# A change to a kernel

A Trainium2 kernel in raw Bass. Each change is traced through the code before it is run; then its result is given, and at the end why.

## The inputs

From the reference program:

~~~python
D_MODEL = 2048
BATCH = 1
SEQ = 256
DEPTH = 1
DEC_BATCH = 8
DEC_SEQ = 8
PAST_LEN = 2048
PAGE_SIZE = 128
N_META = 16
MIX_WIDTH = D_MODEL
GLA_WIDTH = MIX_WIDTH // 2
GLA_HEADS = 4
GLA_DV = GLA_WIDTH // GLA_HEADS
GLA_DK = GLA_DV // 2
GLA_KEY_WIDTH = GLA_HEADS * GLA_DK
GLA_RANK = 16
GLA_GATE_NORM = 16.0
GLA_CHUNK = 64
S5_WIDTH = MIX_WIDTH - GLA_WIDTH
S5_GROUP = 16
S5_GROUPS = S5_WIDTH // S5_GROUP
S5_STATE = 64
N_GROUPS = 4
EXPERTS_PER_GROUP = 8
N_EXPERTS = N_GROUPS * EXPERTS_PER_GROUP
EXPERT_HIDDEN = D_MODEL // 4
TOP_K = 2
EXPERT_BLOCK = 128
EPS = 1e-6
IN_COLS = 2 * GLA_KEY_WIDTH + 2 * GLA_WIDTH + GLA_RANK + S5_WIDTH
kernel_name = 'hymba_gla_s5_hmoe_step'
~~~

The reference program's inputs, by name, type and shape:

~~~text
x_prompt: float32 [1, 256, 2048]
x_sample: float32 [8, 8, 2048]
state_gla: float32 [1, 8, 4, 128, 256]
state_s5_re: float32 [1, 8, 64, 64]
state_s5_im: float32 [1, 8, 64, 64]
meta: float32 [16, 2048]
g_mix: float32 [1, 2048]
w_in: float32 [1, 2048, 4112]
w_gk2: float32 [1, 16, 512]
b_gk: float32 [1, 512]
g_gla: float32 [1, 4, 256]
lam_re: float32 [1, 64, 64]
lam_im: float32 [1, 64, 64]
log_dt: float32 [1, 64]
s5_b_re: float32 [1, 64, 64, 16]
s5_b_im: float32 [1, 64, 64, 16]
s5_c_re: float32 [1, 64, 16, 64]
s5_c_im: float32 [1, 64, 16, 64]
d_skip: float32 [1, 64, 16]
w_glu: float32 [1, 1024, 1024]
b_glu: float32 [1, 1024]
w_out: float32 [1, 2048, 2048]
g_ffn: float32 [1, 2048]
w_rg: float32 [1, 2048, 4]
b_rg: float32 [1, 4]
w_re: float32 [1, 4, 2048, 8]
b_re: float32 [1, 4, 8]
w_gate: float32 [1, 32, 2048, 512]
w_up: float32 [1, 32, 2048, 512]
w_down: float32 [1, 32, 512, 2048]
g_final: float32 [2048]
~~~

## The kernel

This version passes the check below. Parts that the changes do not touch are left out, as marked.

~~~python
import math
from contextlib import ExitStack
import concourse.bass as bass
from concourse import mybir
F32 = mybir.dt.float32
I32 = mybir.dt.int32
U32 = mybir.dt.uint32
BF16 = mybir.dt.bfloat16
ALU = mybir.AluOpType
ACT = mybir.ActivationFunctionType
AX = mybir.AxisListType
D = 2048
KT = D // 128
N_META, SEQ, NSEQ, DSEQ = 16, 256, 8, 8
NPRE = N_META + SEQ
NS = NSEQ * DSEQ
T = NPRE + NS
TO = SEQ + NS
# ... lines 19 to 27 left out
CL = 32
# ... lines 29 to 32 left out
SPC = CL // DSEQ
NG, EPG, NE, HID = 4, 8, 32, 512
CAP = 32
EPR = 4
SLOTS = EPR * CAP
NA = 2 * TO
NOVF = (NA - 1) // (CAP + 1)
NROUND = NE // EPR
# ... lines 41 to 74 left out
    def sync(self):
        if self.n:
            self.eng.wait_ge(self.sem, self.n)
class Region:
    def __init__(self, arena, start, size):
        self.arena, self.at, self.end = arena, start, start + size
    def take(self, *shape, parts=128):
        n = int(math.prod(shape))
        a = self.arena[0:parts, self.at:self.at + n]
        self.at += n
        assert self.at <= self.end, (self.at, self.end)
        if len(shape) == 1:
            return a
        names = "abcd"[:len(shape)]
        return a.rearrange(f"p ({' '.join(names)}) -> p {' '.join(names)}", **dict(zip(names[1:], shape[1:])))
# ... lines 90 to 94 left out
def build(nc, A):
    ctx = ExitStack()
    with ctx:
        def sem(name):
            return ctx.enter_context(nc.semaphore(name))
        arena = ctx.enter_context(nc.sbuf_tensor("arena", [128, ARENA], F32))
        ps = ctx.enter_context(nc.psum_tensor("ps", [128, 8, 512], F32))
# ... lines 102 to 122 left out
        rT = ra.take(8, TO)
# ... lines 124 to 129 left out
        glu_t = [Region(arena, ra.at - 384, 384).take(TO), Region(arena, at_g - T, T).take(TO)]
        xr = arena[0:XT_ROWS, at_v:at_v + 3 * D].rearrange("p (t d) -> p t d", t=3)
# ... lines 132 to 146 left out
        Psel = r.take(3, SLOTS)
        slot = r.take(SLOTS)
        destf = r.take(3, 2)
        toki = r.take(3).bitcast(I32)
        rowid = r.take(1).bitcast(I32)
        fold, slotL = r.take(128), r.take(128)
        Psel2 = Region(arena, r.at, 384).take(3, SLOTS)
        hsel, gfinX = r.take(512), r.take(512)
        xrow0 = Region(arena, at_c + D, D).take(D)
# ... lines 156 to 162 stand in the diff
        GUs = r.take(HID)
        Hs = r.take(4, CAP)
        HT = r.take(4, CAP)
        xrow = r.take(D)
        diag = Region(arena, r.at - D, D).take(3, 4, 128)
        rt = Region(arena, at_b + SIZE_B - 1024, 1024)
        mixT = Region(arena, at_c, SIZE_C).take(16, TO)
        r = Region(arena, at_c, SIZE_C)
        Os = r.take(D)
        slotB, ewtB = r.take(2, TO), r.take(2, TO)
        Wh, Wsel = r.take(2, TO), r.take(TO)
        row_scale, tok = r.take(128), r.take(3, 2)
        r = Region(arena, at_c, 8 * TO)
# ... lines 176 to 179 left out
        r = Region(arena, at_c + 8 * TO, 8 * TO)
# ... lines 181 to 185 left out
        r = Region(arena, at_c + 8 * TO, 512)
# ... lines 187 to 194 left out
        zT = r.take(8, TO)
        at_S = r.at
        S = r.take(H, DV)
# ... lines 198 to 213 left out
        hrow = Region(arena, at_d, 6144).take(3, D)
        hn = Region(arena, at_d + 6144, 6144).take(3, D)
# ... lines 216 to 229 left out
        at_x2 = r.at
        Hp = [r.take(2, 4, NCK + 1) for _ in range(2)]
        dec = [r.take(4, NCK) for _ in range(2)]
        KT_ = r.take(128)
        r = Region(arena, at_x2, 2688)
        Kexp = r.take(SPC, 128)
        Vn = [r.take(DV) for _ in range(2)]
        gT = gmix
# ... lines 238 to 243 stand in the diff
        r = Region(arena, at_x + 128, 128)
        br, ssp, hss = r.take(NL), r.take(3, 8), r.take(8)
        hT = [Region(arena, at_x2 + 2 * TO * b, 2 * TO).take(2, TO) for b in range(2)]
        r = rt
        ewt = r.take(3, 2)
        slotp = r.take(1)
        slotpi = r.take(1).bitcast(I32)
        ovexp = r.take(EPR * NOP).bitcast(I32)
# ... lines 252 to 256 left out
        sloti = r.take(SLOTS).bitcast(I32)
        r = Region(arena, at_b + D + 2 * TO, KT * SLOTS - 2 * TO)
# ... lines 259 to 269 left out
        logT = Region(arena, at_b + D, 2 * TO).take(2, TO, parts=NL)
        r = Region(arena, at_b + D + KT * SLOTS, HID + 4 * CAP + 4 * CAP)
        ovcmp = r.take(EPR * NOP, NE)
        ovf = r.take(EPR * NOP)
        hjunk = Region(arena, at_x2 + 4 * TO, 256).take(256)
# ... lines 275 to 357 left out
        piece_loaded = [sem(f"piece_loaded{i}") for i in range(12)]
# ... lines 359 to 370 left out
        out_a, out_b = sem("out_a"), sem("out_b")
        diag_ready = sem("diag_ready")
        spread_done = sem("spread_done")
        wstep, whalf, wsel_ready = sem("wstep"), sem("whalf"), sem("wsel_ready")
        sc_done = sem("sc_done")
        sc_added = sem("sc_added")
# ... lines 377 to 384 left out
        gains_spread, gfin_ready = sem("gains_spread"), sem("gfin_ready")
# ... lines 386 to 399 left out
        TR = [128, 128, 64]
# ... lines 401 to 419 left out
        def _(sp):
# ... lines 421 to 489 left out
            def expert_weights(e, first, pieces, fine=False):
                step = 1 if fine else 2
                for j in pieces[::step]:
# ... lines 493 to 501 left out
                    sp.dma_start(arena[:, 2048 * j:2048 * (j + step)],
                                 src[bass.ds(e, 1), :, 2048 * at:2048 * (at + step)].rearrange("e p n -> (e p) n"))\
                        .then_inc(piece_loaded[j], 16)
# ... lines 505 to 509 left out
            def store_rows(c):
                cols = slice(256 * c, 256 * c + 256)
# ... lines 512 to 514 left out
                sp.dma_start(hn_rows[SEQ:TO, cols], hrow[0:NS, 2, cols]).then_inc(hn_stored, 16)
            for i in range(2, 8):
# ... lines 517 to 522 left out
                if i == 6:
# ... lines 524 to 526 left out
                    sp.wait_ge(piece_loaded[8], 16)
                    sp.wait_ge(piece_loaded[10], 16)
                    down = A["w_down"][0, 1].rearrange("(p k) n -> p (k n)", k=4)
                    sp.dma_start(arena[:, at_d + 6144:at_d + 6144 + 4096], down[:, 0:4096]).then_inc(piece_loaded[8], 16)
                    sp.dma_start(next_down[2], down[:, 4096:6144]).then_inc(piece_loaded[10], 16)
# ... lines 532 to 535 left out
            sp.dma_start(next_down[3], A["w_down"][0, 1].rearrange("(p k) n -> p (k n)", k=4)[:, 6144:8192])\
                .then_inc(piece_loaded[11], 16)
            sp.wait_ge(piece_loaded[2], 16)
            sp.dma_start(next_first[1], A["w_up"][0, 1].rearrange("(p k) n -> p (k n)", k=KT)[:, 0:2048])\
                .then_inc(piece_loaded[2], 16)
            sp.wait_ge(logits_done, 1)
            sp.wait_ge(h_ss, 24)
            sp.wait_ge(piece_loaded[0], 16)
            sp.dma_start(next_first[0], A["w_gate"][0, 1].rearrange("(p k) n -> p (k n)", k=KT)[:, 0:2048])\
                .then_inc(piece_loaded[0], 16)
            expert_weights(1, 1, [1, 3, 4, 6, 5, 7], True)
            sp.wait_ge(piece_loaded[0], 32)
            sp.wait_ge(piece_loaded[2], 32)
# ... lines 549 to 551 left out
            sp.wait_ge(piece_loaded[8], 32)
            sp.wait_ge(piece_loaded[10], 32)
            expert_weights(2, 1, [8, 9, 10, 11])
            with sp.Fori(3, NE - EPR) as e:
# ... lines 556 to 558 left out
            with sp.If(n_over > 0):
                with sp.Fori(0, NOP) as o:
                    for i in range(EPR):
                        e = sp.value_load(ovexp[0:1, bass.ds(EPR * o + i, 1)], min_val=0, max_val=NE - 1)
                        expert_weights(e, EPR * o + (NE - EPR + i), range(12))
                sp.nop()
            for i in range(EPR):
# ... lines 566 to 571 stand in the diff
            sp.wait_ge(y_scattered, 32)
        @block.gpsimd
        def _(pool):
            gp = nc.gpsimd
            st = Steps(pool, pool_steps)
            def keep(ap, pattern, base, mult, count=masks_made):
# ... lines 578 to 773 left out
            st(gp.iota(sloti, pattern=[[1, SLOTS]], base=0, channel_multiplier=0))
# ... lines 775 to 784 left out
            st(gp.tensor_copy(slotp, slotpi))
# ... lines 786 to 788 left out
            for x in range(2):
                st(gp.tensor_tensor(fold2[:, x], ident[:, 2 * CAP * x:2 * CAP * x + CAP],
                                    ident[:, 2 * CAP * x + CAP:2 * CAP * x + 2 * CAP], ALU.add))
            st(gp.tensor_copy(slotL.rearrange("p (x s) -> p x s", x=4), bc(sloti[:, SLOTS - CAP:SLOTS].unsqueeze(1), 1, 4)))
            st(gp.tensor_scalar(slotq, slotp, float(SLOTS * (NROUND - 1)), None, ALU.add))
            st(gp.tensor_tensor(x4h, hmask, iota32[:, 0:EPR], ALU.mult))
            st.sync()
            st(gp.tensor_scalar(slotL, slotL, float(SLOTS * (NROUND - 1)), None, ALU.add))
            st(gp.tensor_tensor(fold.rearrange("p (x s) -> p x s", x=4), bc(fold2[:, 0:1], 1, 4), bc(fold2[:, 1:2], 1, 4),
                                ALU.add))
# ... lines 799 to 804 stand in the diff
            pool.wait_ge(h_ss, 24)
            pool.wait_ge(gains_loaded, 3 * 16)
            for x in range(4):
                pool.dma_start(gfinX[CAP * x:CAP * x + CAP], A["g_final"][512 * x:512 * x + 512]
                               .rearrange("(a d) -> a d", a=1).broadcast_to([CAP, 512])).then_inc(gains_loaded, 16)
# ... lines 810 to 812 left out
            pool.indirect_dma_start(out=xrow0, out_offset=None, in_=hn_rows,
                                    in_offset=bass.IndirectOffsetOnAxis(ap=rowid, axis=0),
                                    bounds_check=TO - 1, oob_is_err=False).then_inc(rows_loaded, 16)
            pool.wait_ge(spread_done, 2)
            gp.memset(xrow, 0.0).then_inc(xrow_cleared, 1)
            pool.wait_ge(xrow_cleared, 2)
            for m in range(1, NROUND):
# ... lines 820 to 822 left out
                pool.indirect_dma_start(out=xrow, out_offset=None, in_=hn_rows,
                                        in_offset=bass.IndirectOffsetOnAxis(ap=rowid, axis=0),
                                        bounds_check=TO - 1, oob_is_err=False).then_inc(rows_loaded, 16)
# ... lines 826 to 835 left out
        def _(act):
# ... lines 837 to 848 left out
            sc.activation(prm[:, LR:LDT + 1, :], ps[:, 4, 0:3 * NJ].rearrange("p (a j) -> p a j", a=3), ACT.Copy)\
# ... lines 850 to 853 left out
            def square(t):
# ... lines 855 to 857 left out
                ejunk = arena[0:XT_ROWS, D * (t % 2):D * (t % 2) + D]
# ... lines 859 to 868 left out
            sc.activation(MAG4, pr(X), ACT.Exp, scale=float(LC)).then_inc(trig_ready, 1)
            sc.activation(pr(SI), pr(R_), ACT.Sin).then_inc(trig_ready, 1)
            sc.activation(pr(CO), pr(CARG), ACT.Sin).then_inc(trig_ready, 1)
            def copy_states():
                act.wait_ge(prm_turned, 2)
                sc.activation(dR, ps[:, 4, 5 * NJ:6 * NJ], ACT.Copy).then_inc(vec_ready, 1)
                sc.activation(vecs, ps[:, 4, 3 * NJ:3 * NJ + 20], ACT.Copy).then_inc(vec_ready, 1)
                sc.activation(gT2, ps[:, 4, 3 * NJ + 20:3 * NJ + 36], ACT.Copy).then_inc(vec_ready, 1)
                act.wait_ge(xn_turned, 12)
                sc.activation(h0.rearrange("p r b j -> p (r b j)"), ps[:, 7, :], ACT.Copy).then_inc(h0_ready, 1)
            def copy_c():
                for i in range(4):
                    act.wait_ge(pad_turned, i + 1)
                    out = CT[:, i // 2, 4 * (i % 2):4 * (i % 2) + 4, :].rearrange("p c x -> p (c x)")
                    sc.activation(out, ps[:, CB[i], :], ACT.Copy).then_inc(ct_ready, 1)
# ... lines 884 to 890 left out
            def decay(c):
# ... lines 892 to 896 left out
                for q in range(4):
                    j = 4 * c + q
                    sc.activation(dec[c % 2][:, q], s5mask, ACT.Copy, scale=MAG4[:, j:j + 1]).then_inc(dec_ready, 1)
            def keep_last(c):
# ... lines 901 to 907 left out
                for r_ in range(2):
                    sc.activation(hp[:, r_, :, NPC:NCK:DSEQ // LC],
                                  h0[:, r_, :, 4 * c:4 * c + 4].rearrange("p s q -> p q s"), ACT.Copy).then_inc(hl_saved, 1)
# ... lines 911 to 917 left out
            def evacuate(p):
# ... lines 919 to 928 left out
                elif kind == "a":
                    act.wait_ge(xn_turned, 12)
                    sc.activation(aT, src, ACT.Copy).then_inc(proj_read, 1)
# ... lines 932 to 952 left out
                elif kind == "r":
                    sc.activation(rT[:, i, :], src[:, 0:TO], ACT.Silu).then_inc(proj_read, 1)
                else:
                    if i >= 2:
                        act.wait_ge(mix_s5, i - 1)
                    sc.activation(glu_t[i % 2], src[:, 0:TO], ACT.Sigmoid, bias=bglu[:, i:i + 1]).then_inc(proj_read, 1)
# ... lines 959 to 975 left out
            def copy_v(c):
# ... lines 977 to 979 left out
                sc.activation(Vn[c % 2], ps[:, 4, 0:DV], ACT.Copy).then_inc(v_copied, 1)
            def read_o(c):
                if c >= 1:
                    act.wait_ge(o_done, c)
                    st(sc.activation(junk, ps[:, 6, 0:DV], ACT.Square, accum_out=gss[:, c - 1:c]))
                    sc.activation(o_all[:, c - 1, :], ps[:, 6, 0:DV], ACT.Copy).then_inc(o_read, 1)
            def scale_o(chunks):
                for c in chunks:
                    sc.activation(o_all[:, c, :], o_all[:, c, :], ACT.Copy, scale=gss[:, 16 + c:17 + c]).then_inc(o_scaled, 1)
# ... lines 989 to 1025 left out
            for i in range(2):
                act.wait_ge(hl_turned, i + 1)
                sc.activation(hlT[:, 3 * i:3 * i + 3, :], ps[:, 2 + i, 0:384].rearrange("p (a b) -> p a b", b=128),
                              ACT.Copy).then_inc(hl_copied, 1)
            load_table(ACT.Sqrt)
            act.wait_ge(stores, 6 * 16)
            for i in range(8):
                for t in range(3):
# ... lines 1034 to 1036 left out
                    sc.activation(hjunk[0:TR[t]], hrow[0:TR[t], t, 256 * i:256 * i + 256], ACT.Square,
                                  accum_out=ssp[0:TR[t], t, i:i + 1]).then_inc(h_ss, 1)
                for k in range(2):
                    act.wait_ge(hn_turned, 2 * i + k + 1)
                    sc.activation(hT[i % 2][:, k, :], ps[:, 2 + k, 0:TO], ACT.Copy).then_inc(hnT_ready, 1)
            act.wait_ge(logits_done, 1)
            sc.activation(logT[:, 1], ps[64:64 + NL, 7, 0:TO], ACT.Copy).then_inc(logitsT_ready, 1)
            act.wait_ge(h_rstd, 1)
            sc.activation(hss[:, 0:3], hss[:, 0:3], ACT.Sqrt).then_inc(h_rstd, 1)
            def scale_h(t):
                sc.activation(hn[0:TR[t], t, :], hrow[0:TR[t], t, :], ACT.Copy, scale=tok[0:TR[t], t, 1:2])\
                  .then_inc(hn_ready, 1)
            load_table(ACT.Exp)
            for i in range(2):
# ... lines 1051 to 1057 stand in the diff
                act.wait_ge(gu_turned, n + 1)
                sc.activation(Hs, gate_up(i)[:, :, 0, :], ACT.Silu).then_inc(silu_ready, 1)
                if last:
                    return
                first = isinstance(m, int) and m == 0
# ... lines 1063 to 1068 stand in the diff
                    for x in range(2):
                        sc.activation(Os[CAP * i_:CAP * i_ + CAP, 512 * x:512 * x + 512],
                                      ps[CAP * x:CAP * x + CAP, 6 + i_ % 2, :], ACT.Copy).then_inc(out_a, 1)
            def copy_gains(quarters):
                for x in quarters:
                    act.wait_ge(gains_spread, x + 1)
                    sc.activation(gfin[:, 512 * x:512 * x + 512], ps[:, 2 + x % 2, :], ACT.Copy).then_inc(gfin_ready, 1)
            load_table(ACT.Silu)
            expert(0, 0, 0)
            expert(0, 1, None)
# ... lines 1079 to 1081 left out
            expert(0, 2, None)
            expert(0, 3, 1)
            with act.Fori(1, NROUND - 1) as m:
                expert(m, 0, None)
                expert(m, 1, None)
                expert(m, 2, None)
                expert(m, 3, m + 1)
            n_over = act.value_load(novf[0:1, 0:1], min_val=0, max_val=NOP)
            with act.If(n_over > 0):
                with act.Fori(0, NOP) as o:
                    expert(o + (NROUND - 1), 0, o + (NROUND - 1))
                    for i in range(1, EPR):
                        expert(o + (NROUND - 1), i, None)
                act.nop()
            def token_root(t):
                act.wait_ge(last_added, 2 * (t + 1))
                sc.activation(hn[0:TR[t], t, :], hrow[0:TR[t], t, :], ACT.Square, accum_out=ssum[0:TR[t], 8 + t:9 + t])\
                  .then_inc(fin_rstd[t], 1)
                act.wait_ge(fin_ss[t], 1)
# ... lines 1101 to 1110 stand in the diff
            load_table(ACT.Silu)
            act.wait_ge(hsel_done, 1)
            sc.activation(hsel, ps[:, 6, :], ACT.Copy).then_inc(hsel_copied, 1)
# ... lines 1114 to 1120 stand in the diff
        @block.vector
        def _(dve):
            ve = nc.vector
            st = Steps(dve, dve_steps)
            def mean(t):
                v = xss[0:XT_ROWS, t:t + 1]
                dve.wait_ge(xn_sq, t + 1)
                ve.tensor_scalar(v, v, 1.0 / D, EPS, ALU.mult, ALU.add).then_inc(xn_rstd, 1)
# ... lines 1129 to 1180 left out
            for r_ in range(2):
# ... lines 1182 to 1186 left out
                for g2 in range(2):
                    half = slice(64 * g2, 64 * g2 + 64)
                    st(ve.tensor_tensor(padv[half, :, g2, :], ta[half], tc[half], ALU.subtract if r_ == 0 else ALU.add))
            def powers_b(c):
                js = slice(4 * c, 4 * c + 4)
# ... lines 1192 to 1224 left out
            def copy_kernel(c):
                dve.wait_ge(pad_turned, 4 + 2 * c + 1)
                ve.tensor_copy(KT_, ps[:, YB[c % 2], TO:TO + 128]).then_inc(bu_read, 1)
# ... lines 1228 to 1371 left out
            def add_states(c, which=None):
                sample = c >= NCP
                for s_ in which or range(SPC if sample else 1):
                    dve.wait_ge(st_done, st_count(c) + (4 * (s_ // 2) + 3 + s_ % 2 if sample else 2))
                    for h_ in range(H):
                        b_, at = state_bank(c, s_, h_)
# ... lines 1378 to 1437 left out
            ve.tensor_scalar(hss[:, 0:3], hss[:, 0:3], 1.0 / D, EPS, ALU.mult, ALU.add).then_inc(h_rstd, 1)
            dve.wait_ge(logitsT_ready, 1)
            ve.tensor_tensor(logT[:, 0], logT[:, 1], ps[0:NL, 7, 0:TO], ALU.add).then_inc(logitsT_ready, 1)
# ... lines 1441 to 1490 left out
            st(ve.scalar_tensor_tensor(out=u2[4], in0=u2[2], scalar=float(NO_ROW), in1=u2[3], op0=ALU.mult, op1=ALU.add))
            st.sync()
            for t in range(3):
                ve.tensor_scalar(Psel2[:, t], slot, u2[4][:, t, 0:1], None, ALU.is_equal).then_inc(p_half, 1)
            for t in range(3):
                dve.wait_ge(p_half, t + 1)
                ve.scalar_tensor_tensor(out=Psel[:, t], in0=slot, scalar=u2[4][:, t, 1:2], in1=Psel2[:, t],
                                        op0=ALU.is_equal, op1=ALU.add).then_inc(p_ready, 1)
            st(ve.tensor_copy(cnt, ps[:, 4, 3 * NE:4 * NE]))
            st.sync()
            st(ve.tensor_scalar(t32[0], cnt, 1.0, 1.0 / CAP, ALU.max, ALU.mult))
            st.sync()
            st(ve.tensor_scalar(t32[1], t32[0], -(CAP + 1) / (2.0 * CAP), MAGIC, ALU.add, ALU.add))
# ... lines 1504 to 1515 left out
            ve.tensor_scalar(rowid, ps[:, 1, 0:1], -1.0, float(NO_ROW), ALU.mult, ALU.add).then_inc(row_known, 1)
# ... lines 1517 to 1528 left out
            st(ve.tensor_scalar(u2[1], u2[1], float(NE - 1), float(CAP), ALU.add, ALU.mult))
# ... lines 1530 to 1536 left out
            st(ve.tensor_tensor(ovcmp[0:1], bc(ovc[0:1, :].unsqueeze(1), 1, EPR * NOP),
                                bc(iota32[0:1, 0:EPR * NOP].unsqueeze(2), 2, NE), ALU.is_le))
            st.sync()
            st(ve.tensor_reduce(ovf[0:1], ovcmp[0:1], AX.X, ALU.add))
            st(ve.tensor_scalar(ov[0:1, 0:1], ovc[0:1, NE - 1:NE], 0.0, float(NOP), ALU.is_gt, ALU.mult))
            st.sync()
            st(ve.tensor_scalar(ovf[0:1], ovf[0:1], float(NE - 1), None, ALU.min))
# ... lines 1544 to 1548 left out
            def to_diagonals():
                for t in range(3):
                    for k in range(4):
                        src = (destf, ewt)[k // 2][0:TR[t], t, k % 2:k % 2 + 1]
                        ve.tensor_scalar(diag[0:TR[t], t, k, 0:TR[t]], ident[0:TR[t], 0:TR[t]], src, None, ALU.mult)\
                            .then_inc(diag_ready, 1)
            def spread_copies():
                for i, dst in enumerate((slotB, ewtB)):
                    dve.wait_ge(spread_done, i + 1)
                    ve.tensor_copy(dst, ps[:, 4 + 2 * i:6 + 2 * i, 0:TO]).then_inc(spread_copied, 1)
            def way_back(m, column=slotp):
                if isinstance(m, int) and m == 0:
                    dve.wait_ge(spread_copied, 2)
                elif column is not slotp:
                    dve.wait_ge(wsel_ready, m)
                    dve.wait_ge(sc_done, 6 * m)
                else:
                    dve.wait_ge(whalf, m)
                    ve.tensor_scalar(slotp, slotp, float(SLOTS), None, ALU.add).then_inc(wstep, 1)
                    dve.wait_ge(wstep, m)
                    dve.wait_ge(wsel_ready, m)
                    dve.wait_ge(sc_done, 6 * m)
                ve.scalar_tensor_tensor(out=Wh, in0=slotB, scalar=column, in1=ewtB, op0=ALU.is_equal, op1=ALU.mult)\
# ... lines 1572 to 1585 stand in the diff
                    x_parts(inputs, xT if first else xT2)
                    if sel is not None and not start:
                        select(sel)
# ... lines 1589 to 1594 stand in the diff
                    select(sel)
                elif ahead is not None and not late:
                    name_row(ahead)
                if i and inputs is not None:
                    x_parts(inputs)
                dve.wait_ge(silu_ready, n + 1)
                ve.tensor_tensor(HT, Hs, gate_up(i)[:, :, 1, :], ALU.mult)\
                    .then_inc(hid_ready, 1)
                if back:
                    add_part(m - 1, 5)
                if late:
                    to_diagonals()
                elif back:
                    way_back(m, column)
                elif sel is not None and not start:
                    select(sel)
# ... lines 1611 to 1616 stand in the diff
                    for x in range(2, 4):
                        ve.tensor_copy(Os[CAP * i_:CAP * i_ + CAP, 512 * x:512 * x + 512],
                                       ps[CAP * x:CAP * x + CAP, 6 + i_ % 2, :]).then_inc(out_b, 1)
                if late:
                    spread_copies()
                    name_row(ahead)
                    way_back(m, column)
            def name_row(m):
                dve.wait_ge(rows_named, m + 1)
                ve.tensor_scalar(row_scale, ident, ps[:, 3, 1:2], None, ALU.mult)
                ve.tensor_scalar(rowid, ps[:, 3, 0:1], -1.0, float(NO_ROW), ALU.mult, ALU.add).then_inc(row_known, 1)
# ... lines 1628 to 1630 left out
            def x_parts(m, to=xT):
# ... lines 1632 to 1636 left out
                for i in range(4):
# ... lines 1638 to 1640 left out
                    ve.tensor_tensor(to[:, 4 * i:4 * i + 4], ps[:, 2 + i % 2, :].rearrange("p (k t) -> p k t", k=4),
                                     bc(gT[:, 4 * i:4 * i + 4].unsqueeze(2), 2, SLOTS), ALU.mult)\
                      .then_inc((xT_a, xT_b)[i % 2], 1)
            def select(m):
                dve.wait_ge(p_ready, 3 * m)
                ve.tensor_scalar(slot, slot, float(SLOTS), None, ALU.add).then_inc(p_step, 1)
                dve.wait_ge(p_step, m)
                for t in range(3):
                    ve.tensor_scalar(Psel[:, t], slot, destf[:, t, 0:1], None, ALU.is_equal).then_inc(p_half, 1)
                dve.wait_ge(p_half, 3 * m + 3)
                for t in range(3):
                    ve.scalar_tensor_tensor(out=Psel[:, t], in0=slot, scalar=destf[:, t, 1:2], in1=Psel[:, t],
                                            op0=ALU.is_equal, op1=ALU.add).then_inc(p_ready, 1)
            expert(0, 0, 0, None, 1)
            expert(0, 1, None, 1)
            expert(0, 2, None)
            expert(0, 3, 1, None, 2)
            dve.wait_ge(hn_ready, 3)
            with dve.Fori(1, NROUND - 1) as m:
                expert(m, 0, None, m + 1)
                expert(m, 1, None)
                expert(m, 2, None)
                expert(m, 3, m + 1, None, m + 2)
            dve.wait_ge(whalf, NROUND - 1)
            st(ve.tensor_scalar(slotp, slotp, float(SLOTS), None, ALU.add))
            st.sync()
            n_over = dve.value_load(novf[0:1, 0:1], min_val=0, max_val=NOP)
            with dve.If(n_over > 0):
                with dve.Fori(0, NOP) as o:
                    expert(o + (NROUND - 1), 0, o + NROUND, None, o + (NROUND + 1))
                    for i in range(1, EPR):
                        expert(o + (NROUND - 1), i, None)
                dve.nop()
            def last_norm(t):
                rr = slice(0, TR[t])
                x_ = ssum[rr, 8 + t:9 + t]
                dve.wait_ge(fin_rstd[t], 1)
                ve.tensor_scalar(x_, x_, 1.0 / D, EPS, ALU.mult, ALU.add).then_inc(fin_ss[t], 1)
                dve.wait_ge(fin_rstd[t], 2)
                ve.reciprocal(ssum[rr, 12 + t:13 + t], x_).then_inc(fin_ss[t], 1)
                dve.wait_ge(fin_ss[t], 2)
                ve.scalar_tensor_tensor(out=hn[rr, t, :], in0=hrow[rr, t, :], scalar=ssum[rr, 12 + t:13 + t],
                                        in1=gfin[rr], op0=ALU.mult, op1=ALU.mult).then_inc(fin_ready, 1)
            m_last = n_over + (NROUND - 1)
            dve.wait_ge(rconst, 2)
# ... lines 1686 to 1691 stand in the diff
                ve.tensor_scalar(Psel[:, t], slotL, destf[:, t, 0:1], None, ALU.is_equal).then_inc(p_half, 1)
            dve.wait_ge(p_half, 3 * (m_last + 3))
# ... lines 1694 to 1710 stand in the diff
            dve.wait_ge(rowf_ready, 1)
            ve.tensor_tensor(rowf, rowf, xcol, ALU.add).then_inc(rowf_ready, 1)
            dve.wait_ge(rowf_ready, 2)
            ve.tensor_copy(row_p, rowf).then_inc(rows_ready, 1)
            ve.tensor_scalar(rowc, rowf, 4.0 * SEQ, 4.0 * NO_ROW, ALU.is_lt, ALU.mult).then_inc(rowf_ready, 1)
# ... lines 1716 to 1723 left out
            ve.tensor_tensor(HT, Hs, gate_up(EPR - 1)[:, :, 1, :], ALU.mult)\
# ... lines 1725 to 1731 left out
            ve.tensor_scalar(ssq[:, 1:2], ps[:, 1, 2:3], 1.0 / D, EPS, ALU.mult, ALU.add).then_inc(yq_root, 1)
            dve.wait_ge(yq_root, 2)
            ve.reciprocal(ssq[:, 2:3], ssq[:, 1:2]).then_inc(yq_root, 1)
# ... lines 1735 to 1737 left out
            ve.scalar_tensor_tensor(out=yq, in0=yq, scalar=ssq[:, 2:3], in1=gfinX, op0=ALU.mult, op1=ALU.mult)\
                .then_inc(yq_final, 1)
        @block.tensor
        def _(pe):
# ... lines 1742 to 1748 left out
            def repeat_turns(count):
                for k in range(count):
                    te.transpose(ps[:, 7, 0:XT_ROWS], xr[:, 1, k % KT:D:KT], ident[0:XT_ROWS, 0:XT_ROWS])
            for n in range(12):
# ... lines 1753 to 1756 left out
                for k in range(4):
                    mm = te.transpose(ps[:, XB[n % 4], XT_ROWS * k:XT_ROWS * k + XT_ROWS],
                                      xr[:, t, 4 * g + k:D:KT], ident[0:XT_ROWS, 0:XT_ROWS])
# ... lines 1760 to 1801 left out
            def s5_in(c):
# ... lines 1803 to 1805 left out
                te.transpose(ps[:, YB[c % 2], TO:TO + 128], KT_, ident).then_inc(pad_turned, 1)
# ... lines 1807 to 1846 left out
            def gla_back(c):
# ... lines 1848 to 1858 left out
                if c:
                    te.matmul(ps[:, 6, 0:DV], PTm[c % 2], Vn[c % 2], start=True, stop=False, skip_group_check=True)
                    for s_ in range(SPC if sample else 1):
                        for h_ in range(H):
                            rows = slice(CL * h_, CL * h_ + CL)
                            lhs = qexp[:, h_, s_, :] if sample else qT[:, c, h_, :]
                            rhs = sstate[c - NCP][:, s_, h_] if sample else S[:, h_]
                            last = s_ == (SPC if sample else 1) - 1
# ... lines 1867 to 1873 left out
            def states(c, s_, heads):
                for h_ in heads:
                    rows = slice(CL * h_, CL * h_ + CL)
                    b_, at = state_bank(c, s_, h_)
# ... lines 1878 to 1983 left out
            for i in range(8):
# ... lines 1985 to 1987 left out
                for t in range(3):
# ... lines 1989 to 1992 left out
                    for m in range(16):
# ... lines 1994 to 1996 left out
                        else:
                            for x in range(2):
                                mm = te.matmul(ps[NS * x:NS * x + NS, OB[i % 2][t], 0:128], mixT[:, m, SEQ:TO],
# ... lines 2000 to 2013 left out
            for t in range(3):
                mm = te.transpose(ps[0:TR[t], 4, NL * t:NL * t + NL], logT[:, 0, 128 * t:128 * t + TR[t]], ident[0:NL, 0:NL])
# ... lines 2016 to 2018 left out
            for t in range(4):
                for t2 in range(min(t + 1, 3)):
                    mm = te.matmul(ps[:, 4, NE * t:NE * t + NE], (tri16 if t2 == t else ones16)[0:TR[t2]], M01[0:TR[t2], t2, :],
# ... lines 2022 to 2024 left out
            def gather(m):
# ... lines 2026 to 2029 left out
                for i in range(4):
# ... lines 2031 to 2034 left out
                    for k in range(4):
                        for t in range(3):
                            mm = te.matmul(ps[:, 2 + i % 2, SLOTS * k:SLOTS * (k + 1)], hn[0:TR[t], t, 4 * i + k:D:KT],
                                           Psel[0:TR[t], t, :], start=(t == 0), stop=(t == 2))
                    mm.then_inc(x_turned, 1)
            def name_first_rows():
                for t in range(3):
                    pe.wait_ge(p_ready, t + 1)
                    mm = te.matmul(ps[:, 1, 0:2], Psel[0:TR[t], t, :], tok[0:TR[t], t, :], start=(t == 0), stop=(t == 2))
# ... lines 2044 to 2046 left out
            def name_rows(m):
                pe.wait_ge(p_ready, 3 * (m + 1))
                for t in range(3):
                    mm = te.matmul(ps[:, 3, 0:2], Psel[0:TR[t], t, :], tok[0:TR[t], t, :], start=(t == 0), stop=(t == 2))
                mm.then_inc(rows_named, 1)
            def turn_rows(m, quarters=range(4)):
# ... lines 2053 to 2055 left out
                for i in quarters:
# ... lines 2057 to 2062 left out
                    for k in range(4):
                        out = ps[:, 2 + i % 2, SLOTS * k:SLOTS * (k + 1)]
                        if first:
                            mm = te.transpose(out, xrow0[:, 4 * i + k:D:KT], ident)
                        else:
                            mm = te.matmul(out, xrow[:, 4 * i + k:D:KT], row_scale, start=True, stop=True)
                    mm.then_inc(x_turned, 1)
            def spread():
                pe.wait_ge(diag_ready, 12)
                for k in range(4):
                    if k >= 2:
                        pe.wait_ge(out_a, 2 * k - 2)
                        pe.wait_ge(out_b, 2 * k - 2)
                    for t in range(3):
                        mm = te.matmul(ps[:, 4 + k, 128 * t:128 * t + TR[t]], ones[0:TR[t], :],
# ... lines 2078 to 2101 stand in the diff
                for t in range(3):
                    te.matmul(ps[:, 1, 0:1], Psel[0:TR[t], t, :], tok[0:TR[t], t, 0:1], start=(t == 0), stop=(t == 2))
                pe.wait_ge(wrow_ready, 1)
                pe.wait_ge(rconst, 2)
                te.matmul(ps[:, 1, 1:2], fold[SLOTS - CAP:SLOTS, :], wrow[SLOTS - CAP:SLOTS], start=True, stop=True)\
                  .then_inc(rows_named, 1)
                pe.wait_ge(last_added, 6)
                for t in range(3):
                    for x in range(4):
                        mm = te.matmul(ps[CAP * x:CAP * x + CAP, 6, :], Psel[0:TR[t], t, CAP * x:CAP * x + CAP],
                                       hrow[0:TR[t], t, 512 * x:512 * x + 512], start=(t == 0), stop=(t == 2))
                mm.then_inc(hsel_done, 1)
            def spread_gains(quarters):
                pe.wait_ge(gains_loaded, 7 * 16)
                for x in quarters:
                    if x >= 2:
                        pe.wait_ge(gfin_ready, x - 1)
                    te.matmul(ps[:, 2 + x % 2, :], ones[CAP * x:CAP * x + 1, :], gfinX[CAP * x:CAP * x + 1, :],
                              start=True, stop=True).then_inc(gains_spread, 1)
            def expert(m, i, inputs, ahead=None, turned=None, over=False, ending=False):
                n, first = EPR * m + i, isinstance(m, int) and m == 0
                rows, xt = m if turned is None else turned, xT2 if over else xT
# ... lines 2124 to 2126 left out
                last = ending and i == EPR - 1
                if start:
                    name_first_rows()
                    turn_rows(0, range(2))
                else:
                    if over and i == 0:
# ... lines 2133 to 2146 stand in the diff
                        pe.wait_ge(piece_loaded[2 * q + 2], 16 * (n + 1))
                    elif last or late or (first and i == 2 and q == 1):
                        loads = (3 if q == 1 else 2) if last else n
                        pe.wait_ge(piece_loaded[2 * q - 1], 16 * loads)
                        pe.wait_ge(piece_loaded[2 * q + 1], 16 * loads)
                    for k in range(2):
                        for x in range(4):
                            up, at = x // 2, 2 * k + x % 2
                            mm = te.matmul(ps[CAP * x:CAP * x + CAP, 0, :], xt[:, 4 * q + at, CAP * i:CAP * i + CAP],
                                           (next_first[up] if late and q == 0 else wpiece[4 * (q // 2) + 2 * up + q % 2])
                                           [:, HID * at:HID * at + HID],
                                           start=(q == 0 and k == 0), stop=(q == 3 and k == 1))
                        if k == 1:
# ... lines 2160 to 2171 stand in the diff
                    turn_rows(inputs)
                if ahead is not None and not late:
                    name_rows(ahead)
                pe.wait_ge(gu_copied, n + 1)
                if start:
                    pe.wait_ge(rconst, 2)
                for k in range(4):
                    at = 256 * (i % 2) + 2 * CAP * k
                    mm = te.matmul(ps[:, 1, at:at + 2 * CAP], GUs[:, k:HID:4], fold2.rearrange("p x t -> p (x t)"),
                                   start=True, stop=True)
                mm.then_inc(gu_turned, 1)
                if back:
                    add_back(m - 1, 5)
# ... lines 2185 to 2187 left out
                if not first or i >= 2:
                    pe.wait_ge(out_a, 2 * (n - 1))
                    pe.wait_ge(out_b, 2 * (n - 1))
                for k in range(4):
                    if k % 2 == 0:
                        pe.wait_ge(piece_loaded[8 + k], 16 * (n + 1))
                    elif last or (late and k == 3):
                        pe.wait_ge(piece_loaded[8 + k], 32 if last and k == 3 else 16)
                    for x in range(4):
                        mm = te.matmul(ps[CAP * x:CAP * x + CAP, 6 + i % 2, :], HT[:, k, :],
# ... lines 2198 to 2200 left out
                if late:
                    spread()
                    name_rows(ahead)
            expert(0, 0, 0)
            expert(0, 1, None, 1)
            expert(0, 2, None)
            expert(0, 3, 1)
            with pe.Fori(1, NROUND - 1) as m:
                expert(m, 0, None, m + 1)
                expert(m, 1, None)
                expert(m, 2, None)
                expert(m, 3, m + 1)
            pe.wait_ge(small_done, 1)
            n_over = pe.value_load(novf[0:1, 0:1], min_val=0, max_val=NOP)
            with pe.If(n_over > 0):
                with pe.Fori(0, NOP) as o:
                    for i in range(EPR):
                        expert(o + (NROUND - 1), i, None, None, o + NROUND, True)
                pe.nop()
            for i in range(EPR):
                expert(n_over + (NROUND - 1), i, None, None, NROUND - 1, False, True)
            pe.wait_ge(yq_ss, 1)
            te.matmul(ps[:, 1, 2:3], fold, ssq[:, 0:1], start=True, stop=True).then_inc(yq_folded, 1)
# ... lines 2224 to 2229 left out
def kernel(**inputs):
# ... lines 2231 to 2236 left out
    for name in _INS:
        a = _np.ascontiguousarray(inputs[name])
# ... lines 2239 to 2245 left out
~~~

## The check

Each version is built for the chip and then run in the instruction-level simulator with its race detector on. The run must end, and the outputs must be finite and agree with the reference within bounds. A version can fail by a data race, a semaphore race, a deadlock, NaN or inf, wrong values, a read of memory that it has not written, or a refusal by the build. The simulator fills memory that was never written with NaN and refuses most reads of bytes that still belong to an earlier tile.

## Change 1, to the kernel above

~~~diff
--- before.py
+++ after.py
@@ -156,7 +156,7 @@
         yq = Region(arena, at_c + D, 512).take(512)
         xcol, wrow, wq, rowf, rowc = r.take(1), r.take(1), r.take(1), r.take(1), r.take(1)
         row_p, row_s = r.take(1).bitcast(I32), r.take(1).bitcast(I32)
-        ssq, slotq = r.take(4), r.take(1)
+        ssq, slotq, slot3 = r.take(4), r.take(1), r.take(1)
         fold2, x4h = r.take(2, CAP), r.take(EPR)
         r = Region(arena, at_b + D, SIZE_B - D)
         xT = r.take(KT, SLOTS)
@@ -238,6 +238,8 @@
         gfin = Region(arena, at_x2, 2688).take(D)
         xT2 = Region(arena, at_x2, 2688).take(KT, SLOTS)
         next_first = [arena[:, at_x2:at_x2 + 2048], xrow]
+        Wsel3 = Region(arena, at_x2 + D, 640).take(TO)
+        Os3 = xrow[:, 0:512]
         hlT = Region(arena, at_x2, 2688).take(6, 128)
         r = Region(arena, at_x2 + D, 640)
         Wr = r.take(KT, NL)
@@ -566,6 +568,7 @@
                 order = [0, 2, 1, 3, 4, 6, 5, 7, 8, 9, 10, 11] if i == EPR - 1 else range(12)
                 expert_weights(NE - EPR + i, EPR * n_over + (NE - EPR + i), order, i == EPR - 1)
             outs = [A["y_prompt"][0, 0:128, :], A["y_prompt"][0, 128:256, :], A["y_sample"].rearrange("b t d -> (b t) d")]
+            sp.wait_ge(piece_loaded[11], 32)
             for t in range(3):
                 sp.wait_ge(fin_ready, t + 1)
                 sp.dma_start(outs[t], hn[0:TR[t], t, :]).then_inc(y_stored, 16)
@@ -799,6 +802,10 @@
             st(gp.tensor_tensor(x4h[:, 0:2], x4h[:, 0:2], x4h[:, 2:4], ALU.add))
             st.sync()
             st(gp.tensor_tensor(xcol, x4h[:, 0:1], x4h[:, 1:2], ALU.add))
+            st.sync()
+            st(gp.tensor_scalar(slot3, xcol, -float(CAP), float(2 * CAP), ALU.mult, ALU.add))
+            st.sync()
+            st(gp.tensor_tensor(slot3, slot3, slotq, ALU.add))
             st.sync()
             pool.sem_inc(rconst, 1)
             pool.wait_ge(logits_done, 1)
@@ -1051,7 +1058,7 @@
                 act.wait_ge(ex_in, i + 1)
                 x_ = (x4.rearrange("p t g -> p (t g)"), x1.rearrange("p t g -> p (t g)"))[i]
                 sc.activation(x_, x_, ACT.Exp).then_inc(ex_out, 1)
-            def expert(m, i, inputs, last=False):
+            def expert(m, i, inputs, last=False, ending=False):
                 n = EPR * m + i
                 if isinstance(n, int) and n == 0:
                     act.wait_ge(small_done, 1)
@@ -1063,6 +1070,9 @@
                 if first and i == 0:
                     return
                 act.wait_ge(weights_used, 12 * (n + 1))
+                if ending:
+                    sc.activation(Os3[:, 0:256], ps[:, 6, 0:256], ACT.Copy).then_inc(out_a, 2)
+                    return
                 if not first:
                     act.wait_ge(sc_done, 6 * m)
                 for i_ in (0, 1) if first and i == 1 else (i,):
@@ -1101,10 +1111,9 @@
                 sc.activation(ssum[0:TR[t], 8 + t:9 + t], ssum[0:TR[t], 8 + t:9 + t], ACT.Sqrt).then_inc(fin_rstd[t], 1)
             m_last = n_over + (NROUND - 1)
             expert(m_last, 0, m_last)
+            copy_gains((0, 1, 2, 3))
             expert(m_last, 1, None)
-            copy_gains((0, 1))
-            expert(m_last, 2, None)
-            copy_gains((2, 3))
+            expert(m_last, 2, None, False, True)
             load_table(ACT.Sqrt)
             for t in range(3):
                 token_root(t)
@@ -1114,7 +1123,7 @@
             expert(m_last, 3, None, True)
             load_table(ACT.Sqrt)
             act.wait_ge(yq_ready, 1)
-            act.wait_ge(sc_done, 6 * m_last + 6)
+            act.wait_ge(sc_done, 6 * m_last + 12)
             sc.activation(Os[:, 0:512], yq, ACT.Square, accum_out=ssq[:, 0:1]).then_inc(yq_ss, 1)
             act.wait_ge(yq_root, 1)
             sc.activation(ssq[:, 1:2], ssq[:, 1:2], ACT.Sqrt).then_inc(yq_root, 1)
@@ -1572,14 +1581,14 @@
                     .then_inc(whalf, 1)
                 dve.wait_ge(whalf, m + 1)
                 ve.tensor_tensor(Wsel, Wh[:, 0], Wh[:, 1], ALU.add).then_inc(wsel_ready, 1)
-            def add_part(m, i, last=False):
+            def add_part(m, i, ending=False, last=False):
                 t, j = i // 2, i % 2
-                b_ = 2 if last and j else 4
-                dve.wait_ge(sc_done, 6 * m + i + 1)
+                b_ = 2 if ending and j else 4
+                dve.wait_ge(sc_done, 6 * m + i + (7 if last else 1))
                 d_ = hrow[0:TR[t], t, 1024 * j:1024 * j + 1024]
                 ve.tensor_tensor(d_, d_, ps[0:TR[t], b_:b_ + 2, :].rearrange("p b c -> p (b c)"), ALU.add)\
                     .then_inc(last_added if last else sc_added, 1)
-            def expert(m, i, inputs, ahead=None, sel=None, column=slotp):
+            def expert(m, i, inputs, ahead=None, sel=None, column=slotp, ending=False):
                 n, first = EPR * m + i, isinstance(m, int) and m == 0
                 back, start, late = i == 0 and not first, first and not i, first and i == 1
                 if i == 0 and inputs is not None:
@@ -1589,6 +1598,9 @@
                 if back:
                     for x in range(5):
                         add_part(m - 1, x)
+                if ending:
+                    for x in range(6):
+                        add_part(m, x, True)
                 dve.wait_ge(weights_used, 12 * n + 8)
                 ve.tensor_copy(GUs, ps[:, 0, :]).then_inc(gu_copied, 1)
                 if start:
@@ -1611,6 +1623,9 @@
                 if start:
                     return
                 dve.wait_ge(weights_used, 12 * (n + 1))
+                if ending:
+                    ve.tensor_copy(Os3[:, 256:512], ps[:, 6, 256:512]).then_inc(out_b, 2)
+                    return
                 if not first:
                     dve.wait_ge(sc_done, 6 * m)
                 for i_ in (0, 1) if late else (i,):
@@ -1686,6 +1701,10 @@
             expert(m_last, 0, None, None, None, slotq)
             dve.wait_ge(wsel_ready, m_last + 1)
             ve.tensor_reduce(wrow, Wsel, AX.X, ALU.add).then_inc(wrow_ready, 1)
+            ve.scalar_tensor_tensor(out=Wh, in0=slotB, scalar=slot3, in1=ewtB, op0=ALU.is_equal, op1=ALU.mult)\
+                .then_inc(whalf, 1)
+            dve.wait_ge(whalf, m_last + 2)
+            ve.tensor_tensor(Wsel3, Wh[:, 0], Wh[:, 1], ALU.add).then_inc(wsel_ready, 1)
             expert(m_last, 1, None)
             dve.wait_ge(p_ready, 3 * (m_last + 2))
             for t in range(3):
@@ -1694,17 +1713,13 @@
             for t in range(3):
                 ve.scalar_tensor_tensor(out=Psel[:, t], in0=slotL, scalar=destf[:, t, 1:2], in1=Psel[:, t],
                                         op0=ALU.is_equal, op1=ALU.add).then_inc(p_ready, 1)
-            expert(m_last, 2, None)
+            expert(m_last, 2, None, None, None, slotp, True)
             n = EPR * m_last + (EPR - 1)
-            add_part(m_last, 0, True)
-            add_part(m_last, 1, True)
-            add_part(m_last, 2, True)
+            for x in range(6):
+                add_part(m_last, x, True, True)
             dve.wait_ge(gfin_ready, 4)
             last_norm(0)
-            add_part(m_last, 3, True)
-            add_part(m_last, 4, True)
             last_norm(1)
-            add_part(m_last, 5, True)
             dve.wait_ge(rows_named, NROUND + 1)
             ve.tensor_copy(wq, ps[:, 1, 1:2]).then_inc(wq_ready, 1)
             ve.tensor_scalar(rowf, ps[:, 1, 0:1], -4.0, 4.0 * NO_ROW, ALU.mult, ALU.add).then_inc(rowf_ready, 1)
@@ -2078,24 +2093,46 @@
                                        diag[0:TR[t], t, k, 0:TR[t]], start=True, stop=True)
                     if k % 2:
                         mm.then_inc(spread_done, 1)
-            def add_back(m, i, last=False):
+            def add_back(m, i):
                 t, j = i // 2, i % 2
-                b_ = 2 if last and i % 2 else 4
-                rows = slice(0, SLOTS - CAP if last else SLOTS)
                 if i == 0:
-                    if last:
-                        pe.wait_ge(sc_added, 6 * m)
-                    done = EPR - 1 if last else EPR
-                    pe.wait_ge(out_a, 2 * EPR * m + 2 * done)
-                    pe.wait_ge(out_b, 2 * EPR * m + 2 * done)
+                    pe.wait_ge(out_a, 2 * EPR * (m + 1))
+                    pe.wait_ge(out_b, 2 * EPR * (m + 1))
                     pe.wait_ge(wsel_ready, m + 1)
-                elif not last:
+                else:
                     pe.wait_ge(sc_added, 6 * m + i)
+                for x in range(2):
+                    mm = te.matmul(ps[0:TR[t], 4 + x, :], Wsel[:, 128 * t:128 * t + TR[t]],
+                                   Os[:, 1024 * j + 512 * x:1024 * j + 512 * x + 512], start=True, stop=True)
+                mm.then_inc(sc_done, 1)
+            def add_back_pair(m, i):
+                t, j = i // 2, i % 2
+                if i == 0:
+                    pe.wait_ge(gfin_ready, 4)
+                    pe.wait_ge(sc_added, 6 * m)
+                    pe.wait_ge(out_a, 2 * EPR * m + 4)
+                    pe.wait_ge(out_b, 2 * EPR * m + 4)
+                    pe.wait_ge(wsel_ready, m + 1)
                 elif i >= 2:
+                    pe.wait_ge(sc_added, 6 * m + i - 1)
+                for x in range(2):
+                    mm = te.matmul(ps[0:TR[t], 4 - 2 * j + x, :], Wsel[0:2 * CAP, 128 * t:128 * t + TR[t]],
+                                   Os[0:2 * CAP, 1024 * j + 512 * x:1024 * j + 512 * x + 512], start=True, stop=True)
+                mm.then_inc(sc_done, 1)
+            def add_back_third(m, i):
+                t, j = i // 2, i % 2
+                if i == 0:
+                    pe.wait_ge(out_a, 2 * EPR * m + 6)
+                    pe.wait_ge(out_b, 2 * EPR * m + 6)
+                    pe.wait_ge(wsel_ready, m + 2)
+                if i < 2:
+                    pe.wait_ge(sc_added, 6 * m + 5 + i)
+                else:
                     pe.wait_ge(last_added, i - 1)
                 for x in range(2):
-                    mm = te.matmul(ps[0:TR[t], b_ + x, :], Wsel[rows, 128 * t:128 * t + TR[t]],
-                                   Os[rows, 1024 * j + 512 * x:1024 * j + 512 * x + 512], start=True, stop=True)
+                    g = slice(CAP * (2 * j + x), CAP * (2 * j + x) + CAP)
+                    mm = te.matmul(ps[0:TR[t], 4 - 2 * j + x, :], Wsel3[g, 128 * t:128 * t + TR[t]], Os3[g, :],
+                                   start=True, stop=True)
                 mm.then_inc(sc_done, 1)
             def take_rows(m):
                 pe.wait_ge(p_ready, 3 * (m + 3))
@@ -2133,14 +2170,13 @@
                         gather(rows)
                     pe.wait_ge(xT_a, 2 * rows + 2)
                     pe.wait_ge(xT_b, 2 * rows + 2)
-                if last:
-                    pe.wait_ge(gfin_ready, 4)
-                    for x in range(4):
-                        add_back(m, x, True)
                 for q in range(4):
                     if start:
                         pe.wait_ge((xT_a, xT_b)[q % 2], q // 2 + 1)
-                    if last and q == 3:
+                    if last and q < 3:
+                        add_back_third(m, 2 * q)
+                        add_back_third(m, 2 * q + 1)
+                    if last and q == 2:
                         take_rows(m)
                     if q % 2 == 0:
                         pe.wait_ge(piece_loaded[2 * q], 16 * (n + 1))
@@ -2160,12 +2196,13 @@
                             mm.then_inc(weights_used, 2)
                         if back and q in (1, 2):
                             add_back(m - 1, 2 * (q - 1) + k)
-                        if last and q < 2 and k == 1:
-                            add_back(m, 4 + q, True)
                     if start and q < 2:
                         turn_rows(0, range(2 + q, 3 + q))
-                    if ending and i in (1, 2) and q == 1:
-                        spread_gains((2 * i - 2, 2 * i - 1))
+                    if ending and i == 1 and q in (1, 2):
+                        spread_gains((2 * q - 2, 2 * q - 1))
+                    if ending and i == 2 and q < 3:
+                        add_back_pair(m, 2 * q)
+                        add_back_pair(m, 2 * q + 1)
                 if back:
                     add_back(m - 1, 4)
                 elif i and inputs is not None:
~~~

### Trace

1. Hunks in order.
- `slot3` is a new one-column buffer.
- `Wsel3` is 320 columns at `at_x2 + D`, and `Os3 = xrow[:, 0:512]`.
- SP gains `sp.wait_ge(piece_loaded[11], 32)`.
- GpSimd computes `slot3` before `rconst`.
- ACT gains an `ending` branch reading PSUM bank 6 columns 0:256, with `out_a` by 2. `copy_gains` moves before expert 1, and the `Os` junk write waits `6 * m_last + 12`.
- - DVE: `add_part` gets `ending` beside `last`. The `ending` expert does six adds and reads bank 6 columns 256:512. `Wsel3` is computed, and all six last adds come before the norms.
- PE: `add_back` is split into plain, `add_back_pair` (experts 0 and 1) and `add_back_third` (expert 2). `spread_gains` moves wholly into expert 1.

2. `slot3` value. For partition p = 32x + s, `slotq` is p + 896 and `xcol` appears to be x. Then `-32x + 64 + p + 896` = 960 + s, the slot of expert 2 of the last round. `st.sync()` stands before each dependent step and before `pool.sem_inc(rconst, 1)`. DVE waits `rconst` 2 before the last round. The writer precedes the reader.

3. Do the new buffers overlap live data? `gfin` and `xT2` cover `at_x2` to +2048, and `Wsel3` covers +2048 to +2368. `Wr`, `hlT` and `Kexp`, which also reach there, belong to earlier phases. `xrow` last serves `turn_rows` for round 7, which PE reads in `expert(6, 3)`; the overflow rounds use `gather` into `xT2`. Expert 2 of the last round comes much later, ordered through `weights_used`. No overlap in use.

4. `Wh` is rewritten for `Wsel3`. `wsel_ready` at `m_last + 1` is waited first, so the earlier sum out of `Wh` has ended. `whalf` stands at `m_last + 1` and becomes `m_last + 2`, the value waited. `wsel_ready` becomes `m_last + 2`, which `add_back_third` waits with m = m_last. `yq` shares bytes with `slotB`, but it belongs to the final expert, after these reads on DVE's own chain. Those counts agree.

5. Moved gains. ACT finishes expert 0, then waits `gains_spread` 1 to 4. PE in expert 1 spreads quarters 0 and 1 after q = 1, then 2 and 3 after q = 2, waiting `gfin_ready` 1 and 2. ACT supplies these without needing anything later from PE. Afterwards ACT enters expert 1 and waits `gu_turned`. No cycle. Banks 2 and 3 have no other writer in that expert.

6. Pair counts, with m = m_last. Before expert 2, `out_a` and `out_b` reach 8m + 4, the value in `add_back_pair`. Pair i uses banks 4,5 for even i and 2,3 for odd i. Pair 0 waits `gfin_ready` 4 and `sc_added` 6m. Pair 2 waits 6m + 1, so part 0 has left bank 4; pair 5 waits 6m + 4, so part 3 has left banks 2,3. DVE runs its six `add_part(m, x, True)` ahead of `weights_used` 12n + 8, and `ending` selects the same bank 2. PE needs no `gu_copied` before its pairs end. The chain runs.

7. Third counts. Expert 2's `out_a` and `out_b` add 2 each, giving 8m + 6 as waited. Third 0 waits `sc_added` 6m + 5 (pair 4 out of bank 4) and third 1 waits 6m + 6 (pair 5 out of bank 2). Third i ≥ 2 waits `last_added` i − 1, so third i − 2 has been added. DVE's last adds wait `sc_done` 6m + 7 to 6m + 12. `take_rows` then waits `last_added` 6, after third 5 has been issued. It cannot stall itself.

8. Third operands. For half j and x, `g` is rows 32(2j + x). Expert 2's PSUM holds quarter 2j + x of the 2048 columns on just those partitions, so `Os3[g, :]` matches `d_` columns 1024j + 512x. Both operands start at the same partition, a multiple of 32, and the two row tiles of one third write different banks, so the row-tile conflict of the Trainium skill's PSUM page does not arise.

9. The new SP wait. Pieces with odd numbers are incremented only by separate loads. `next_down[3]` gives piece 11 its first 16, and the last expert's fine load gives the second. The wait of 32 is met without needing an output store.

10. Expert 2's evacuation. Down-projection output is `ps[CAP * x:CAP * x + CAP, 6 + i % 2, :]`, so with i = 2 it fills bank 6, all four quadrants, 512 columns. ACT then does:
`act.wait_ge(weights_used, 12 * (n + 1))`, `sc.activation(Os3[:, 0:256], ps[:, 6, 0:256], ACT.Copy)`.
DVE does:
`dve.wait_ge(weights_used, 12 * (n + 1))`, `ve.tensor_copy(Os3[:, 256:512], ps[:, 6, 256:512])`.
Both wait for the same count, and neither waits for `out_a` or `out_b` of the other. Both read bank 6 on all 128 partitions. Is an unordered pair of reads allowed when the columns are disjoint?

11. The Trainium skill's page "PSUM — Partial Sum Buffer" says no: ScalarE and VectorE in one bank and one 32-partition quadrant at once raise a collision, reads against reads included, with disjoint columns no excuse. The normal branch keeps the engines apart: ACT reads `x in range(2)` (partitions 0 to 63) and DVE reads `range(2, 4)` (64 to 127), different quadrants. The new branch divides by columns and loses that. Does another chain separate them? ACT arrives from `Hs` having set `silu_ready`, and DVE from `HT` having set `hid_ready`. PE's down matmuls follow `hid_ready` and release both through the last `weights_used`. So both start together, with no overflow needed.

12. Remaining places. `Os[:, 0:512]` is overwritten as junk only after `sc_done` 6m + 12, so every pair read of `Os` is over. `take_rows` writes bank 6 after the thirds waited `out_a` and `out_b` 8m + 6, so both readers have left it. `token_root` waits `last_added` before reading `hrow`, and `last_norm` follows ACT's increments of `fin_rstd`.

13. Weighing. Arithmetic, semaphore counts and buffer lifetimes come out right. The one fault found is step 10: two engines unordered in bank 6 over the same quadrants. It is met on every schedule that lets both leave the common wait. The doubt is whether the detector treats a pair of reads at disjoint columns as a conflict; the printed lines hold no other ordering. The forecast is a PSUM bank conflict reported as a race, with a moderate chance that the check does not count it.

Verdict before the run: it fails with a data race (chance of passing: 45 in 100).

### Result

The version failed with a data race.

~~~text
PsumBankConflict: PSUM bank conflict (core 0): DVE READ(ps) and the earlier Activation READ(ps) both use PSUM bank 6, partitions 0-31, and nothing orders them: the earlier instruction is Activation instruction #613 and engine DVE is only synchronized with Activation instructions through #612.
Prior Instruction I-1967 : ACT Activation out=[dt.float32@arena_set+29440:[[53188, 128], [1, 256]]] in=[dt.float32@ps_set+3072:[[4096, 128], [1, 256]], 0, 1, 0] func=ActivationFunctionType.Copy  update:S[out_a]+=2
Current Instruction I-3654 : DVE TensorCopy out=[dt.float32@arena_set+29696:[[53188, 128], [1, 256]]] in=[dt.float32@ps_set+3328:[[4096, 128], [1, 256]]]  update:S[out_b]+=2
~~~

## Trying a fix

Step 10 already found it. The message pairs ACT's `ps[:, 6, 0:256]` read, instruction #613, with DVE's `ps[:, 6, 256:512]` read; DVE is synchronized with ACT only through #612. A repair must give each engine its own quadrants of bank 6 with all 512 columns, as the normal branch does.

~~~diff
--- before.py
+++ after.py
@@ -1072,5 +1072,5 @@
                 act.wait_ge(weights_used, 12 * (n + 1))
                 if ending:
-                    sc.activation(Os3[:, 0:256], ps[:, 6, 0:256], ACT.Copy).then_inc(out_a, 2)
+                    sc.activation(Os3[0:2 * CAP], ps[0:2 * CAP, 6, :], ACT.Copy).then_inc(out_a, 2)
                     return
                 if not first:
@@ -1625,5 +1625,5 @@
                 dve.wait_ge(weights_used, 12 * (n + 1))
                 if ending:
-                    ve.tensor_copy(Os3[:, 256:512], ps[:, 6, 256:512]).then_inc(out_b, 2)
+                    ve.tensor_copy(Os3[2 * CAP:4 * CAP], ps[2 * CAP:4 * CAP, 6, :]).then_inc(out_b, 2)
                     return
                 if not first:
~~~

ACT now reads partitions 0 to 63 and DVE 64 to 127, so the two reads share no quadrant of bank 6. Together they still fill all 128 rows and 512 columns of `Os3`, and `out_a` and `out_b` still rise by 2 each. PE waits for both before the thirds, so their operands are complete. No space or count changes. What remains is a later fault that the first stop hid, in the thirds, the moved gains or the left-out lines. Chance of passing: 83 in 100.

The patched version passed the check.

The run confirms that the split by partitions removes the reported conflict and that no other fault the check looks for lay behind it. The version was not run on a chip. The patch cures the fault: ACT and DVE now use different quadrants of bank 6. It adds no wait and keeps the two copies free to overlap. The printed lines show no second place to mend. The statement before that run that a repair "must" give each engine its own quadrants was too strict: a semaphore wait that orders the two copies would also remove the conflict, though the copies could then not overlap.

## Why change 1 failed

The deciding rule is from the Trainium skill's PSUM page: two engines may not use one bank and one 32-partition quadrant at once, while different quadrants of one bank may be accessed together. Before the change the `x in range(2)` and `range(2, 4)` loops protected these reads. A chip would be harmed too: by that page, overlapping reads raise `PSUM_COLLISION` and mostly return wrong data (not run here).

The trace in hindsight. The forecast before the first run was right, and steps 10 and 11 decided it. Step 3 is false in saying of `Wsel3` that "`Wr`, `hlT` and `Kexp`, which also reach there": `hlT` takes 6 x 128 = 768 columns from `at_x2` and `Kexp` takes 4 x 128 = 512, so both end before +2048, while `Wr` starts there. Its conclusion does not depend on that.

The doubt in step 13, whether the detector counts reads at disjoint columns, is settled: it does. Step 2 took the meaning of `xcol` and of `slotp` partly from left-out lines. Step 11's `hid_ready` link on PE is also unprinted. The patched version passed with the counts of steps 6 and 7 unchanged.

To carry over. When a PSUM evacuation is divided between ScalarE and VectorE, check that the division is by bank or 32-partition quadrant, or that a semaphore orders the two; disjoint columns of one bank do not separate even two reads.
